# A change to a kernel

A Trainium2 kernel in raw Bass. Each change is traced through the code before it is run; then its result is given, and at the end why.

## The inputs

From the reference program:

~~~python
D_MODEL = 1024
BATCH = 1
SEQ = 512
DEPTH = 1
DEC_BATCH = 8
DEC_SEQ = 4
PAST_LEN = 2048
PAGE_SIZE = 128
HEAD_DIM = 64
RWKV_HEADS = D_MODEL // (2 * HEAD_DIM)
C_A = RWKV_HEADS * HEAD_DIM
R_DECAY = 32
R_ICLR = 32
R_GATE = 96
RW_IN = 3 * C_A + R_DECAY + R_ICLR + R_GATE
NSA_HEADS = D_MODEL // (2 * HEAD_DIM)
NSA_KV_HEADS = 2
NSA_GROUP = NSA_HEADS // NSA_KV_HEADS
C_B = NSA_HEADS * HEAD_DIM
KV_W = 2 * NSA_KV_HEADS * HEAD_DIM
CMP_LEN = 32
CMP_STRIDE = 16
CMP_RATIO = CMP_LEN // CMP_STRIDE
CMP_HIDDEN = HEAD_DIM
SEL_BLOCK = 64
N_SEL = 16
WINDOW = 512
Q_BLOCK = 64
OFF_Q = RW_IN
OFF_KVC = OFF_Q + C_B
OFF_KVS = OFF_KVC + KV_W
OFF_KVW = OFF_KVS + KV_W
OFF_NG = OFF_KVW + KV_W
OFF_MG = OFF_NG + 3 * NSA_HEADS
N_IN = OFF_MG + 2 * D_MODEL
N_GROUPS = 4
EXPERTS_PER_GROUP = 8
N_EXPERTS = N_GROUPS * EXPERTS_PER_GROUP
TOP_K = 2
D_EXPERT = D_MODEL // 2
MOE_BLOCK = 128
RMS_EPS = 1e-6
GN_EPS = 64e-5
NEG_INF = -1e30
FORCE_SCORE = 1e6
F32 = jnp.float32
~~~

The reference program's inputs, by name, type and shape:

~~~text
x_prompt: float32 [1, 512, 1024]
x_sample: float32 [8, 4, 1024]
cache_cmp_kv: float32 [1, 160, 128, 2, 2, 64]
cache_slc_kv: float32 [1, 160, 128, 2, 2, 64]
cache_win_kv: float32 [1, 8, 512, 2, 2, 64]
state_wkv: float32 [1, 8, 8, 64, 64]
state_shift: float32 [1, 8, 1696]
page_table: int32 [8, 16]
norm1: float32 [1, 1024]
w_in: float32 [1, 1024, 5048]
mu_shift: float32 [1, 1696]
w0: float32 [1, 512]
w_decay_up: float32 [1, 32, 512]
a0: float32 [1, 512]
w_iclr_up: float32 [1, 32, 512]
w_gate_up: float32 [1, 96, 512]
k_k: float32 [1, 512]
k_a: float32 [1, 512]
r_k: float32 [1, 8, 64]
ln_x_w: float32 [1, 512]
ln_x_b: float32 [1, 512]
q_norm: float32 [1, 64]
kc_norm: float32 [1, 64]
ks_norm: float32 [1, 64]
kw_norm: float32 [1, 64]
cmp_pe_k: float32 [1, 32, 64]
cmp_w1_k: float32 [1, 32, 64, 64]
cmp_b1_k: float32 [1, 64]
cmp_w2_k: float32 [1, 64, 64]
cmp_pe_v: float32 [1, 32, 64]
cmp_w1_v: float32 [1, 32, 64, 64]
cmp_b1_v: float32 [1, 64]
cmp_w2_v: float32 [1, 64, 64]
w_branch_a: float32 [1, 512, 1024]
w_branch_b: float32 [1, 512, 1024]
w_out: float32 [1, 1024, 1024]
norm2: float32 [1, 1024]
w_route_group: float32 [1, 1024, 4]
b_route_group: float32 [1, 4]
w_route_expert: float32 [1, 1024, 32]
b_route_expert: float32 [1, 32]
w_exp_gate: float32 [1, 32, 1024, 512]
w_exp_up: float32 [1, 32, 1024, 512]
w_exp_down: float32 [1, 32, 512, 1024]
~~~

## The kernel

This version passes the check below. Parts that the changes do not touch are left out, as marked.

~~~python
from contextlib import ExitStack
import concourse.bass as bass
from concourse import mybir
import numpy as np
F32 = mybir.dt.float32
F32R = mybir.dt.float32r
I32 = mybir.dt.int32
U32 = mybir.dt.uint32
ALU = mybir.AluOpType
ACT = mybir.ActivationFunctionType
AX_X = mybir.AxisListType.X
P = 128
D = 1024
KC = D // P
# ... lines 15 to 18 left out
HD = 64
# ... lines 20 to 22 left out
TP = NCH * CH
LV = 5
PAGE, NPAGES, PAST = 128, 16, 2048
NKC_P = (TPR - 32) // 16 + 1
NKC_S = (PAST + TS - 32) // 16 + 1
NSB = -(-(PAST + TS) // HD)
HR = 128
# ... lines 30 to 35 stand in the diff
def shape_constants():
    c = {}
    p = np.arange(P)
    c["ident"] = np.eye(P)
    c["blockones"] = (p[:, None] // HD == p[None, :] // HD)
# ... lines 41 to 93 left out
        self.eng, self.sem, self.n = eng, sem, 0
# ... lines 95 to 102 left out
def project_inputs(nc, io, PS, sem, cst, z):
    with ExitStack() as ctx:
        def t(name, shape, dt=F32):
            return ctx.enter_context(nc.sbuf_tensor(name, shape, dt))
# ... lines 107 to 137 left out
        root_in, root_out = sem("p1_root_in"), sem("p1_root_out")
# ... lines 139 to 145 left out
        with nc.Block() as block:
            @block.sync
            def _(sp):
# ... lines 149 to 152 left out
                for s in range(len(slabs)):
# ... lines 154 to 159 left out
                    sp.dma_start(w[:, s % NW, :, 0:wd], io["w_in"][s]).then_inc(w_ready[s % NW], 16)
# ... lines 161 to 214 left out
            def _(act):
                act.wait_ge(x_in, 16)
                for c in range(KC):
                    nc.scalar.activation(sq[:, c, :], xT[:, c, :], ACT.Square).then_inc(squared, 1)
                act.wait_ge(root_in, 1)
                nc.scalar.activation(rstd[:], rstd[:], ACT.Sqrt).then_inc(root_out, 1)
                def root(k):
                    m, nh = tok_units[k][3], 8 if tok_units[k][1] == "q" else 2
                    act.wait_ge(root_in, k + 2)
                    nc.scalar.activation(ssh[0:m, 0:nh], ssh[0:m, 0:nh], ACT.Sqrt).then_inc(root_out, 1)
                act.wait_ge(zeroed, 1)
                for i, (s, kind, a, m, b) in enumerate(units):
                    if kind == "T":
                        if i % 2 == 0:
                            act.wait_ge(mm_done, i + 1)
                            nc.scalar.activation(two(z[0:m, b, 0:T]), unit_psum(i), ACT.Copy).then_inc(evac_act, 1)
# ... lines 231 to 235 left out
                    if kind == "kvwg":
                        nc.scalar.activation(gate[0:m, k % NEV, :], unit_psum(i)[:, 256:280], ACT.Sigmoid).then_inc(gated, 1)
                        nc.scalar.activation(ev[0:m, k % NEV, 0:256], unit_psum(i)[:, 0:256], ACT.Copy).then_inc(evac_act, 1)
                    else:
                        nc.scalar.activation(ev[0:m, k % NEV, :], unit_psum(i), ACT.Copy).then_inc(evac_act, 1)
# ... lines 241 to 244 left out
            def _(dve):
                link = Chain(dve, dchain)
                dve.wait_ge(sumsq, 1)
                link(nc.vector.tensor_scalar(rstd[:], PS[:, 3072:3072 + T], 1.0 / D, RMS_EPS, ALU.mult, ALU.add))
                dve.sem_inc(root_in, 1)
                dve.wait_ge(root_out, 1)
                link(nc.vector.reciprocal(rstd[:], rstd[:]))
# ... lines 252 to 254 left out
                    nc.vector.scalar_tensor_tensor(out=hT[:, c, :], in0=xT[:, c, :], scalar=io["P"]("norm1", c),
                                                   in1=rstd[:], op0=ALU.mult, op1=ALU.mult).then_inc(h_ready, 1)
# ... lines 257 to 261 left out
                for k, (s, kind, i, m, width) in enumerate(tok_units):
# ... lines 263 to 268 left out
                    link(nc.vector.tensor_scalar(ssh[0:m, 0:nh], ssh[0:m, 0:nh], 1.0 / HD, RMS_EPS, ALU.mult, ALU.add))
                    dve.sem_inc(root_in, 1)
                    dve.wait_ge(root_out, k + 2)
                    link(nc.vector.reciprocal(ssh[0:m, 0:nh], ssh[0:m, 0:nh]))
# ... lines 273 to 275 left out
def rwkv(nc, io, PS, sem, cst, z):
    Pm = io["P"]
    with ExitStack() as ctx:
        def t(name, shape, dt=F32):
            return ctx.enter_context(nc.sbuf_tensor(name, shape, dt))
# ... lines 281 to 326 left out
        root_in, root_out = sem("r_root_in"), sem("r_root_out")
# ... lines 328 to 359 left out
        with nc.Block() as block:
# ... lines 361 to 378 left out
            def _(dve):
# ... lines 380 to 416 left out
                for c in range(4):
                    dve.wait_ge(kk_mm, c + 1)
                    link(V.tensor_scalar(kka[:, c, 0:T], wide(c), 1e-24, None, ALU.max))
                    dve.sem_inc(root_in, 1)
                    dve.wait_ge(root_out, c + 1)
# ... lines 422 to 519 left out
                dve.sem_inc(root_in, 1)
                dve.wait_ge(root_out, 5)
# ... lines 522 to 531 left out
            def _(act):
# ... lines 533 to 539 left out
                for c in range(4):
# ... lines 541 to 545 left out
                    A(g_[:, c, 0:T], wide(3 * c + 2), ACT.Copy).then_inc(lora_out, 1)
                for c in range(4):
                    act.wait_ge(root_in, c + 1)
                    A(kka[:, c, 0:T], kka[:, c, 0:T], ACT.Sqrt).then_inc(root_out, 1)
# ... lines 550 to 558 left out
                def level(c, l):
                    act.wait_ge(x_mm, c * LV + l + 1)
                    A(parity(X[:, :, xl(l)], l, 0), packed(psX, l), ACT.Copy).then_inc(x_out, 1)
                for c in range(-1, NCH):
                    if c < NCH - 1:
                        if c + 1 == NCH - 1:
                            act.wait_ge(s_init, 1)
                            act.wait_ge(sat_mm, 1)
                            A(SAT[:, :, :, 0:TSM], psSAT[:, :, :, 0:TSM], ACT.Copy).then_inc(sat_out, 1)
                        act.wait_ge(gram, c + 2)
                        A(tok[(c + 1) % 2], psTok, ACT.Copy).then_inc(tok_out, 1)
                    if c >= 0:
                        act.wait_ge(u0_mm, c + 1)
                        A(U0[:], psU0, ACT.Copy).then_inc(u0_out, 1)
# ... lines 573 to 575 left out
                        A(U[:], psU, ACT.Copy).then_inc(u_out, 1)
                    if c < NCH - 1:
                        level(c + 1, 0)
                    if c >= 0:
                        act.wait_ge(y_mm, c + 1)
                        A(Yt[:, c], psY, ACT.Copy).then_inc(y_out, 1)
# ... lines 582 to 584 left out
                act.wait_ge(root_in, 5)
                A(st2[:], st2[:], ACT.Sqrt).then_inc(root_out, 1)
# ... lines 587 to 729 left out
def load_pages(eng, table, dst, pool, half, arrived):
    for b in range(4):
        with eng.Fori(0, NPAGES // 4) as i:
            pages = [eng.value_load(table[0:1, bass.ds(4 * i + ((4 * half + b) * NPAGES + j), 1)], min_val=0,
                                    max_val=pool.shape[0] - 1) for j in range(4)]
            for j, page in enumerate(pages):
                src = pool[bass.ds(page, 1)].rearrange("a p k t -> p (a k) t")
                eng.dma_start(dst(b, 4 * i + j), src).then_inc(arrived, 16)
def compress(nc, io, PS, sem, cst, table, kcT_p, vc_p, kcT_s, vc_s):
    with ExitStack() as ctx:
        def t(name, shape, dt=F32):
            return ctx.enter_context(nc.sbuf_tensor(name, shape, dt))
# ... lines 742 to 745 left out
        rows = t("c_rows", [P, 4, 256])
# ... lines 747 to 752 left out
        ss = t("c_ss", [P, 8])
        kdup = t("c_kdup", [P, 2, 2, HD])
        w_in, rows_in, pages = sem("c_w_in"), sem("c_rows_in"), [sem("c_pages0"), sem("c_pages1")]
# ... lines 756 to 758 left out
        kc_mm, kc_out, root_in, root_out = sem("c_kc_mm"), sem("c_kc_out"), sem("c_root_in"), sem("c_root_out")
        normed, kT_mm, kT_out, dchain = sem("c_normed"), sem("c_kT_mm"), sem("c_kT_out"), sem("c_dchain")
        ins = [(NKC_P, 1), (4 * NKC_S, 4), (4 * NKC_S, 4)]
        with nc.Block() as block:
# ... lines 763 to 771 left out
            def _(pool):
# ... lines 773 to 775 left out
                for g in range(2):
                    h = slice(64 * g, 64 * g + 64)
                    pool.dma_start(w1[h, :, :, h], io["cmp_w1"]).then_inc(w_in, 16)
                    pool.dma_start(w2[h, :, h], io["cmp_w2"]).then_inc(w_in, 16)
                    pool.dma_start(pe2[h], io["cmp_pe"]).then_inc(w_in, 16)
                pool.dma_start(gain[:], io["kc_gain"]).then_inc(w_in, 16)
            @block.tensor
            def _(pe):
# ... lines 784 to 790 left out
                pe.wait_ge(w_in, 112)
# ... lines 792 to 833 left out
            def _(act):
                A = nc.scalar.activation
                act.wait_ge(tr_mm, 1)
                A(cTp[:], PS[:, 0:1024].rearrange("p (k t) -> p k t", k=2), ACT.Copy).then_inc(tr_out, 1)
                act.wait_ge(bias_out, 1)
                for r, (n, nb) in enumerate(ins):
# ... lines 840 to 846 left out
                    act.wait_ge(root_in, r + 1)
                    A(ss[0:nk, 0:2 * nb], ss[0:nk, 0:2 * nb], ACT.Sqrt).then_inc(root_out, 1)
            @block.vector
            def _(dve):
# ... lines 851 to 857 left out
                dve.wait_ge(w_in, 112)
                for r, (n, nb) in enumerate(ins):
# ... lines 860 to 873 left out
                    dve.sem_inc(root_in, 1)
                    dve.wait_ge(root_out, r + 1)
# ... lines 876 to 894 left out
def prompt_attention(nc, io, PS, sem, cst, kcT_p, vc_p, table, kv, wkv):
    with ExitStack() as ctx:
        def t(name, shape, dt=F32):
            return ctx.enter_context(nc.sbuf_tensor(name, shape, dt))
# ... lines 899 to 929 left out
        with nc.Block() as block:
# ... lines 931 to 954 left out
            def _(pe):
                M, X = nc.tensor.matmul, nc.tensor.transpose
                pe.wait_ge(rows_in, n_in)
                for j in range(8):
                    o = 512 * j
                    for i in range(4):
                        src = qrow[:, i, j * P:j * P + P] if j < 4 else \
# ... lines 962 to 994 left out
                def turn(u):
                    i, hh = units[u]
                    pe.wait_ge(exped, u + 1)
                    if u:
                        pe.wait_ge(pT_act, u)
                        pe.wait_ge(pT_dve, u)
                    for br in range(2):
                        for j in range(i + 1):
                            last = X(psP(br)[:, j * P:j * P + P], E[:, u % 2, br, j * P:j * P + P], cst["ident"])
                    last.then_inc(pT_mm, 1)
                def values(u):
# ... lines 1006 to 1016 left out
                    if hh == 7:
# ... lines 1018 to 1022 left out
                        for c in range(4):
                            last = X(psP(0)[:, c * P:c * P + P], ob[:, i, c * P:c * P + P], cst["ident"])
                        last.then_inc(ob_mm, 1)
                        pe.wait_ge(ob_out, i + 1)
                for k in range(N + 2):
                    if k < N:
                        scores(k)
                    if 1 <= k <= N:
                        turn(k - 1)
# ... lines 1032 to 1034 left out
            def _(dve):
# ... lines 1036 to 1047 left out
                for par in range(2):
                    src = PS[:, 512 * par:512 * par + 16 * NKC_P].rearrange("p (u n) -> p u n", n=NKC_P)
                    link(V.tensor_tensor(tiles(Ec[:, par]), tiles(src), neg, ALU.add))
# ... lines 1051 to 1058 left out
                link(V.reciprocal(cs[:], cs[:]))
                for par in range(2):
                    c3 = cs[:, par].rearrange("p (i h) -> p i h", i=4)
                    link(V.tensor_tensor(c3, c3, gate[:, :, 0, par:8:2], ALU.mult))
# ... lines 1063 to 1080 left out
                def weigh(u):
# ... lines 1082 to 1084 left out
                    link(V.reciprocal(c, sm[:, u % 2, :]))
# ... lines 1086 to 1108 left out
            def _(act):
                A = nc.scalar.activation
                def ob_copy(i):
                    act.wait_ge(ob_mm, i + 1)
                    nc.scalar.activation(obT[:, :, i * P:i * P + P], psP(0).rearrange("p (c t) -> p c t", c=4),
                                         ACT.Copy).then_inc(ob_out, 1)
                for j in range(0, 8, 2):
                    act.wait_ge(tr_mm, j + 1)
                    dst = qT[:, j, :] if j < 4 else kT[:, (j - 4) // 2, (j - 4) % 2, :]
                    A(dst, PS[:, 512 * j:512 * j + 512], ACT.Copy).then_inc(tr_out, 1)
                act.wait_ge(c_in, 1)
                A(Ec[:], Ec[:], ACT.Exp, scale=0.125).then_inc(c_exp, 1)
                for i in (0, 2):
                    act.wait_ge(cT_mm, i + 1)
                    A(pcT[0:NKC_P, i], PS[0:NKC_P, 1024 * i:1024 * i + 1024].rearrange("p (h t) -> p h t", h=8), ACT.Copy
                      ).then_inc(cT_out, 1)
                for k in range(N + 1):
                    if k < N:
# ... lines 1127 to 1132 left out
                        for br in range(2):
                            last = A(E[:, k % 2, br, 0:n], psS(k, br)[:, 0:n], ACT.Exp, bias=mx[:, k % 2, br:br + 1],
                                     scale=0.125, accum_out=sm[:, k % 2, br:br + 1])
                        last.then_inc(exped, 1)
                    if k >= 1:
# ... lines 1138 to 1142 left out
                        A(pT[:, u % 2, 0, 0:P * (i + 1)], psP(0)[:, 0:P * (i + 1)], ACT.Copy).then_inc(pT_act, 1)
# ... lines 1144 to 1146 left out
def sample_attention(nc, io, PS, sem, cst, kcT_s, vc_s, table, kv_first, wkv):
    with ExitStack() as ctx:
        def t(name, shape, dt=F32):
            return ctx.enter_context(nc.sbuf_tensor(name, shape, dt))
# ... lines 1151 to 1177 left out
        WINB, MISC, OB = 2560, 3072, 3584
        turns = [5, 5, 5, 5, 2]
        with nc.Block() as block:
            @block.sync
            def _(sp):
# ... lines 1183 to 1186 left out
                load_pages(sp, table, lambda b, i: kvs[1][:, b, bass.ds(i, 1)].rearrange("p a k t -> p (a k) t"),
# ... lines 1188 to 1195 left out
            def _(pe):
                M, X = nc.tensor.matmul, nc.tensor.transpose
                id32 = cst["ident"][0:TSM, 0:TSM]
# ... lines 1199 to 1205 left out
                for hf in range(2):
# ... lines 1207 to 1230 left out
                    X(PS[0:NKC_S, MISC:MISC + P], Ec[:, 0:NKC_S], cst["ident"]).then_inc(pc_mm, 1)
# ... lines 1232 to 1238 left out
                    for rnd, n in enumerate(turns):
# ... lines 1240 to 1243 left out
                        for j in range(n):
                            if rnd == 4:
                                src, w = ((Es, PAST), (Ew, 512))[j]
                                last = X(PS[0:TSM, o + j * P:o + j * P + P], src[:, w:w + TSM], cst["ident"])
                            else:
                                src = Es[:, k * P:k * P + P] if k < 16 else Ew[:, (k - 16) * P:(k - 15) * P]
                                last = X(PS[:, o + j * P:o + j * P + P], src, cst["ident"])
# ... lines 1251 to 1267 left out
                    X(PS[0:HD, MISC + 256:MISC + 384], o64[:], cst["ident"]).then_inc(back_mm, 1)
            @block.scalar
            def _(act):
                A = nc.scalar.activation
                for hf in range(2):
                    act.wait_ge(cexp_in, hf + 1)
                    A(Ec[:, 0:NKC_S], Ec[:, 0:NKC_S], ACT.Exp, bias=mx[:, 0:1], scale=0.125,
                      accum_out=sm[:, 0:1]).then_inc(cexp_out, 1)
                    act.wait_ge(e_in, hf + 1)
                    A(Es[:], Es[:], ACT.Exp, bias=mx[:, 1:2], scale=0.125, accum_out=sm[:, 1:2])
                    A(Ew[:], Ew[:], ACT.Exp, bias=mx[:, 2:3], scale=0.125, accum_out=sm[:, 2:3]).then_inc(e_out, 1)
            @block.vector
            def _(dve):
# ... lines 1281 to 1284 left out
                for hh in range(8):
                    g, par = hh // 4, hh % 2
                    src = PS[64 * par:64 * par + 64, 32 * (hh // 2):32 * (hh // 2) + 32]
                    link(V.tensor_copy(Q[64 * g:64 * g + 64, :, g * 16 + hh % 4 * 4:g * 16 + hh % 4 * 4 + 4],
                                       src.rearrange("p (b t) -> p b t", t=TS)))
                link(V.tensor_copy(nT[:], PS[:, 128:192].rearrange("p (k t) -> p k t", k=2)))
                dve.sem_inc(prep_out, 1)
                for hf in range(2):
# ... lines 1293 to 1305 left out
                    link(V.reciprocal(sm[:, 0:1], sm[:, 0:1]))
# ... lines 1307 to 1342 left out
                    link(V.reciprocal(sm[:, 1:3], sm[:, 1:3]))
# ... lines 1344 to 1353 left out
                    dve.wait_ge(back_mm, hf + 1)
                    src = PS[0:HD, MISC + 256:MISC + 384].rearrange("p (b c a t) -> p a c b t", b=4, c=4, a=2)
                    for par in range(2):
                        for c in range(4):
# ... lines 1358 to 1364 stand in the diff
        x1 = t("m_x1", [P, 5, D])
        hT = t("m_hT", [P, KC, T])
        oT = t("m_oT", [P, 2, 4, T])
        wg = t("m_wg", [P, 2, 2, KC, P])
# ... lines 1369 to 1378 stand in the diff
        h2T = hT
        gl, g8, gi = t("m_gl", [P, 5, 8]), t("m_g8", [P, 5, 8]), t("m_gi", [P, 5, 8], U32)
        gf, em = t("m_gf", [P, 5, 1]), t("m_em", [P, 5, NE])
        e8, ei, ef = t("m_e8", [P, 5, 8]), t("m_ei", [P, 5, 8], U32), t("m_ef", [P, 5, 2])
# ... lines 1383 to 1390 left out
        ins, small_in = sem("m_ins"), sem("m_small_in")
        wg_in, wo_in = [sem("m_wg_in0"), sem("m_wg_in1")], sem("m_wo_in")
        gates_mm, sig_out, merged = sem("m_gates_mm"), sem("m_sig_out"), sem("m_merged")
        out_mm, x1_ready = sem("m_out_mm"), sem("m_x1_ready")
        sq_out, root_in, root_out = sem("m_sq_out"), sem("m_root_in"), sem("m_root_out")
        h2_ready, h2T_mm, h2T_out, h2_stored = sem("m_h2_ready"), sem("m_h2T_mm"), sem("m_h2T_out"), sem("m_h2_stored")
# ... lines 1397 to 1402 stand in the diff
            return PS[:, 2048 * n + 512 * k:2048 * n + 512 * k + TH]
        with nc.Block() as block:
            @block.sync
            def _(sp):
                sp.dma_start(hT[:], io["h_dram"]).then_inc(ins, 16)
                sp.dma_start(oT[:, 0], io["oa_dram"]).then_inc(ins, 16)
                sp.dma_start(oT[:, 1], io["ob_dram"]).then_inc(ins, 16)
                for j in range(KC):
                    if j >= 2:
                        sp.wait_ge(gates_mm, 2 * j - 2)
                    for k in range(2):
# ... lines 1414 to 1430 stand in the diff
                pool.dma_start(wr[:], io["w_route"]).then_inc(small_in, 16)
                pool.dma_start(br[:], io["b_route"]).then_inc(small_in, 16)
                for i in range(5):
                    pool.dma_start(x1[0:rows[i], i, :], io["x"][i * P:i * P + rows[i], :]).then_inc(small_in, 16)
# ... lines 1435 to 1439 left out
                for i in range(5):
                    for k in range(2):
                        pool.indirect_dma_start(io["slots_dram"],
                                                bass.IndirectOffsetOnAxis(ap=addri[0:rows[i], i, k:k + 1], axis=0),
# ... lines 1444 to 1446 left out
            def _(pe):
                M = nc.tensor.matmul
                pe.wait_ge(ins, 48)
                for j in range(KC):
                    pe.wait_ge(wg_in[j % 2], 64 * (j // 2 + 1))
                    for n in range(2):
# ... lines 1453 to 1455 left out
                        for k in range(2):
                            for c in range(KC):
                                M(gate_ps(k, n), wg[:, j % 2, k, c, :], hT[:, c, ns], start=(c == 0), stop=(c == KC - 1))
                            for c in range(4):
                                last = M(gate_ps(2 + k, n), wb[:, j % 2, k, c, :], oT[:, k, c, ns],
# ... lines 1461 to 1491 stand in the diff
                        M(PS[0:rows[i], 3584 + 32 * i:3616 + 32 * i],
                          cst["ones"][0:rows[i2], 0:rows[i]] if i2 < i else cst["before"][0:rows[i2], 0:rows[i]],
                          ohs[0:rows[i2], i2, :], start=(i2 == 0), stop=(i2 == i))
                for i in range(5):
# ... lines 1496 to 1499 left out
            def _(act):
                A = nc.scalar.activation
                for u in range(2 * KC):
                    n = u % 2
                    act.wait_ge(gates_mm, u + 1)
                    if u >= 2:
# ... lines 1506 to 1522 stand in the diff
            @block.vector
            def _(dve):
                link = Chain(dve, dchain)
                V = nc.vector
                link(V.memset(ss[:], 1.0))
                link(V.memset(gl[:], NEG))
                link(V.memset(lg[:], 0.0))
                for u in range(2 * KC):
                    j, n = u // 2, u % 2
                    dve.wait_ge(sig_out, u + 1)
                    ps = PS[:, 2048 * n + 1024:2048 * n + 2048].rearrange("p (k t) -> p k t", k=2)[:, :, 0:TH]
# ... lines 1534 to 1558 stand in the diff
                link(V.tensor_copy(gl[:, :, 0:4], lg[:, :, 0:4]))
                for i in range(5):
                    link(V.max(g8[:, i, :], gl[:, i, :]))
                    link(V.max_index(gi[:, i, :], g8[:, i, :], gl[:, i, :]))
                link(V.tensor_copy(gf[:], gi[:, :, 0:1]))
# ... lines 1564 to 1580 left out
                link(V.reciprocal(gs[:], gs[:]))
                link(V.tensor_scalar(wk[:, :, 0:1], dd[:], 1.0, None, ALU.add))
                link(V.reciprocal(wk[:, :, 0:1], wk[:, :, 0:1]))
                link(V.tensor_tensor(wk[:, :, 0:1], wk[:, :, 0:1], gs[:].unsqueeze(2), ALU.mult))
                link(V.tensor_tensor(wk[:, :, 1:2], wk[:, :, 0:1], dd[:], ALU.mult))
# ... lines 1586 to 1614 left out
                                     cst["iota_o"].unsqueeze(2).to_broadcast([P, NOV, NE]), ALU.is_le))
                link(V.reduce_sum(ovs[:], ov[:], AX_X))
                link(V.tensor_scalar(ovs[:], ovs[:], float(NE - 1), None, ALU.min))
                link(V.tensor_copy(ids[:, NE:NBLK], ovs[:]))
# ... lines 1619 to 1632 stand in the diff
        xs = t("e_xs", [P, 2, KC, 2 * CAP], F32R)
        hs = t("e_hs", [P, FC, 2 * CAP], F32R)
        g_lo, u_lo, y_lo = t("e_g_lo", [CAP, DE]), t("e_u_lo", [CAP, DE]), t("e_y_lo", [CAP, D])
        g, u = t("e_g", [CAP, DE]), t("e_u", [CAP, DE])
        ye = t("e_ye", [CAP, 2, D])
# ... lines 1638 to 1641 left out
        w_in = [sem(f"e_w_in{k}") for k in range(6)]
        hi_done, lo_done = sem("e_hi_done"), sem("e_lo_done")
# ... lines 1644 to 1659 left out
                with eng.If(j < over):
                    body(j)
        with nc.Block() as block:
            @block.sync
# ... lines 1664 to 1677 stand in the diff
                each_overflow(sp, lambda j: load(sp.value_load(ids[0:1, bass.ds(j + NE, 1)], min_val=0, max_val=NE - 1),
                                                 j + NE))
            @block.gpsimd
            def _(pool):
# ... lines 1682 to 1688 left out
                def gather(n, b, count):
                    nc.gpsimd.tensor_copy(gi[:, b:b + 1], toks[:, bass.ds(n, 1)]).then_inc(idx_ready, 1)
                    wait(idx_ready, count)
                    pool.indirect_dma_start(xe[:, b, :], None, io["h2_dram"],
                                            bass.IndirectOffsetOnAxis(ap=gi[:, b:b + 1], axis=0),
                                            bounds_check=T - 1, oob_is_err=False).then_inc(x_in[b], 16)
                def scatter(n, b, count):
                    nc.gpsimd.tensor_copy(si[:, b:b + 1], slots[:, bass.ds(n, 1)]).then_inc(idx_ready, 1)
                    wait(idx_ready, count)
                    pool.indirect_dma_start(io["y2_dram"], bass.IndirectOffsetOnAxis(ap=si[:, b:b + 1], axis=0),
# ... lines 1699 to 1720 left out
            def _(pe):
                M, X = nc.tensor.matmul, nc.tensor.transpose
                def rows_in(n, b, arrivals, first=False):
# ... lines 1724 to 1727 left out
                    for c in range(KC):
                        last = X(psX[:, c, :], xe[:, b, c:D:KC], cst["ident"][0:CAP, 0:CAP])
# ... lines 1730 to 1736 left out
                def gate(n, b, first=False):
                    pe.wait_ge(xl_done, n + 1)
                    pe.wait_ge(lo_done, 6 * n + 2)
                    if not first:
                        pe.wait_ge(g_out, n)
                    product(psG, xs[:, b], 0, KC, DE).then_inc(gate_mm, 1)
                def up(n, b, first=False):
                    pe.wait_ge(lo_done, 6 * n + 4)
                    if not first:
                        pe.wait_ge(u_out, n)
                    product(psU, xs[:, b], 1, KC, DE).then_inc(up_mm, 1)
                def hidden(n, first=False):
# ... lines 1749 to 1752 left out
                    for c in range(FC):
                        last = X(psH[:, c, :], g[:, c:DE:FC], cst["ident"][0:CAP, 0:CAP])
                    last.then_inc(h_mm, 1)
                def down(n, first=False):
                    pe.wait_ge(hl_done, n + 1)
                    pe.wait_ge(lo_done, 6 * n + 6)
                    if not first:
                        pe.wait_ge(y_out, n)
                    for hf in range(2):
                        last = product(psY[:, 512 * hf:512 * hf + 512], hs, 2, FC, D, 512 * hf)
# ... lines 1763 to 1801 left out
            def _(act):
                A = nc.scalar.activation
                def split(n, k, first=False):
                    act.wait_ge(w_in[k], 16 * n + 16)
                    if not first:
                        act.wait_ge(freed[k // 2], n)
                    o = (k % 2) * HW
                    A(hi[k // 2][:, o:o + HW], raw[k][:], ACT.Copy).then_inc(hi_done, 1)
                def rows_hi(n, b, first=False):
# ... lines 1811 to 1813 left out
                    A(xs[:, b, :, top], psX, ACT.Copy).then_inc(xh_done, 1)
                def halves_out(n, first=False):
# ... lines 1816 to 1818 left out
                    A(g_lo[:], psG[low], ACT.Copy).then_inc(g_lo_out, 1)
# ... lines 1820 to 1822 left out
                    A(u_lo[:], psU[low], ACT.Copy).then_inc(u_lo_out, 1)
                    act.wait_ge(g_out, n + 1)
                    A(g[:], g[:], ACT.Silu).then_inc(silu_out, 1)
                def hidden_hi(n, first=False):
# ... lines 1827 to 1829 left out
                    A(hs[:, :, top], psH, ACT.Copy).then_inc(hh_done, 1)
                def y_low(n, first=False):
# ... lines 1832 to 1834 left out
                    A(y_lo[:], psY[low], ACT.Copy).then_inc(y_lo_out, 1)
# ... lines 1836 to 1870 left out
            def _(dve):
                V = nc.vector
                def rest(n, k):
                    dve.wait_ge(hi_done, 6 * n + (k + 1))
                    o = (k % 2) * HW
                    V.tensor_tensor(lo[k // 2][:, o:o + HW], raw[k][:], hi[k // 2][:, o:o + HW].bitcast(F32),
                                    ALU.subtract).then_inc(lo_done, 1)
                def rows_lo(n, b):
                    dve.wait_ge(xh_done, n + 1)
                    V.tensor_tensor(xs[:, b, :, low], psX, xs[:, b, :, top].bitcast(F32), ALU.subtract).then_inc(xl_done, 1)
# ... lines 1881 to 1938 left out
def combine(nc, io, PS, sem, wk):
    with ExitStack() as ctx:
        y2 = ctx.enter_context(nc.sbuf_tensor("f_y2", [P, 5, 2, D], F32))
        x1 = ctx.enter_context(nc.sbuf_tensor("f_x1", [P, 5, D], F32))
        y_in, done, stored = [sem(f"f_y_in{i}") for i in range(5)], sem("f_done"), sem("f_stored")
        rows = [min(P, T - i * P) for i in range(5)]
        with nc.Block() as block:
            @block.sync
            def _(sp):
                for i in range(5):
                    sp.dma_start(x1[0:rows[i], i], io["x1_dram"][0:rows[i], i]).then_inc(y_in[i], 16)
                    sp.dma_start(y2[0:rows[i], i], io["y2_dram"][2 * i * P:2 * (i * P + rows[i]), :].rearrange(
                        "(p k) n -> p k n", k=2)).then_inc(y_in[i], 16)
                for i in range(5):
                    sp.wait_ge(done, 2 * i + 2)
                    sp.dma_start(io["y"][i * P:i * P + rows[i], :], x1[0:rows[i], i, :]).then_inc(stored, 16)
                sp.wait_ge(stored, 80)
            @block.vector
            def _(dve):
                for i in range(5):
                    r = rows[i]
                    dve.wait_ge(y_in[i], 32)
                    for k in range(2):
                        nc.vector.scalar_tensor_tensor(out=x1[0:r, i, :], in0=y2[0:r, i, k, :], scalar=wk[0:r, i, k:k + 1],
                                                       in1=x1[0:r, i, :], op0=ALU.mult, op1=ALU.add).then_inc(done, 1)
                        dve.wait_ge(done, 2 * i + k + 1)
def build(nc, io):
    with ExitStack() as ctx:
        def stage(run, *args):
            own = []
            def sem(name):
                own.append(nc.alloc_semaphore(name))
                return own[-1]
            run(nc, io, PS, sem, *args)
            nc.clear_and_free_semaphores(own)
            nc.all_engine_barrier()
        PS = ctx.enter_context(nc.psum_tensor("PS", [P, 4096], F32))
        cst_t = ctx.enter_context(nc.sbuf_tensor("cst", [P, CONSTS.shape[1]], F32))
        par = ctx.enter_context(nc.sbuf_tensor("par", [P, NPAR], F32))
# ... lines 1978 to 1983 left out
        cst = Consts()
        io["par_sb"] = par
        io["P"] = lambda name, c=0: par[:, PAR_AT[name][0] + c:PAR_AT[name][0] + c + 1]
        with nc.sbuf_tensor("z", [P, 14, TP], F32) as z:
            stage(project_inputs, cst, z)
            stage(rwkv, cst, z)
        with ExitStack() as c2:
            kcT_p = c2.enter_context(nc.sbuf_tensor("kcT_p", [P, 2, NKC_P], F32))
            vc_p = c2.enter_context(nc.sbuf_tensor("vc_p", [32, P], F32))
            kcT_s = c2.enter_context(nc.sbuf_tensor("kcT_s", [P, NB, NKC_S], F32))
            vc_s = c2.enter_context(nc.sbuf_tensor("vc_s", [P, NB, P], F32))
            table = c2.enter_context(nc.sbuf_tensor("table", [1, NB * NPAGES], I32))
            stage(compress, cst, table, kcT_p, vc_p, kcT_s, vc_s)
            kv = c2.enter_context(nc.sbuf_tensor("kv", [P, 4, NPAGES, 2, PAGE], F32))
            wkv = c2.enter_context(nc.sbuf_tensor("wkv", [P, 4, 4, 2, P], F32))
# ... lines 1999 to 2006 stand in the diff
def low_rank(v):
    lead = v.shape[:-1]
    o = np.zeros(lead + (14, P), v.dtype)
    o[..., 0:12, :] = v[..., 0:1536].reshape(lead + (12, P))
# ... lines 2011 to 2015 left out
def kernel(**inputs):
# ... lines 2017 to 2021 left out
    arrays, io = {}, {}
# ... lines 2023 to 2025 left out
        io[name] = nc.dram_tensor("in_" + name, a.shape, mybir.dt.from_np(a.dtype), kind="ExternalInput").ap()
    def take(name, shape):
        io[name] = nc.dram_tensor("out_" + name, shape, F32, kind="ExternalOutput").ap()
    def scratch(name, shape, dt=F32):
        io[name] = nc.dram_tensor("scratch_" + name, shape, dt, kind="Internal").ap()
    tokens = np.concatenate([w["x_prompt"].reshape(TPR, D), w["x_sample"].reshape(TSM, D)], 0)
# ... lines 2032 to 2039 left out
    wi, cuts = w["w_in"], [(0, 512), (512, 1024), (1024, 1536), (1536, 1696), (1696, 2208), (2208, 2720), (2720, 3000)]
    for i, (a, b) in enumerate(cuts):
        give(f"w_in{i}", slab(wi[:, a:b]))
    io["w_in"] = [io[f"w_in{i}"] for i in range(len(cuts))]
# ... lines 2044 to 2053 left out
    take("y", (T, D))
# ... lines 2055 to 2061 left out
    scratch("h2_dram", (T, D))
    scratch("y2_dram", (2 * T, D))
    scratch("slots_dram", (CAP * NBLK, 1), I32)
    scratch("ids_dram", (1, NBLK + 1), I32)
    scratch("x1_dram", (P, 5, D))
# ... lines 2067 to 2079 left out
    give("w_out", w["w_out"].reshape(KC, P, 2, D // 2).transpose(2, 1, 0, 3))
    give("norm2_rows", np.broadcast_to(w["norm2"][None], (P, D)))
    give("w_route", slab(np.concatenate([w["w_route_group"], w["w_route_expert"]], 1)))
    give("b_route", np.broadcast_to(np.concatenate([w["b_route_group"], w["b_route_expert"]])[None], (P, 36)))
    for k in ("w_exp_gate", "w_exp_up", "w_exp_down"):
# ... lines 2085 to 2090 left out
    (cp, cs), (sp, ss), (wp, ws) = rows(o["kvc"]), rows(o["kvs"]), rows(o["kvw"])
# ... lines 2092 to 2095 left out
    return (o["y"][0:TPR].reshape(1, TPR, D), o["y"][TPR:].reshape(NB, TS, D), cp, sp, wp, wkv_p, sh[None, 0:1],
            cs, ss, o["win_s"].reshape(1, NB, 512, 2, 2, HD), wkv_s, sh[None, 1:])
~~~

## The check

Each version is built for the chip and then run in the instruction-level simulator with its race detector on. The run must end, and the outputs must be finite and agree with the reference within bounds. A version can fail by a data race, a semaphore race, a deadlock, NaN or inf, wrong values, a read of memory that it has not written, or a refusal by the build. The simulator fills memory that was never written with NaN and refuses most reads of bytes that still belong to an earlier tile.

## Change 1, to the kernel above

~~~diff
--- before.py
+++ after.py
@@ -30,6 +30,7 @@
 NE, CAP = 32, 64
 NOV = (2 * T - 1) // CAP
 NBLK = NE + NOV
+HW = D * (D // 2) // P // 2
 NEG = -1e30
 RMS_EPS, GN_EPS = 1e-6, 64e-5
 DECAY = -float(np.exp(-0.5))
@@ -1358,7 +1359,7 @@
                             dst = obT[64 * par:64 * par + 64, c, 16 * hf:16 * hf + 16].rearrange("p (b t) -> p b t", t=TS)
                             link(V.tensor_copy(dst, src[:, par, c]))
                     dve.sem_inc(back_out, 1)
-def merge_and_route(nc, io, PS, sem, cst, wk):
+def merge_and_route(nc, io, PS, sem, cst, wk, raw):
     with ExitStack() as ctx:
         def t(name, shape, dt=F32, c=ctx):
             return c.enter_context(nc.sbuf_tensor(name, shape, dt))
@@ -1369,10 +1370,10 @@
         wb = t("m_wb", [P, 2, 2, 4, P])
         mT = t("m_mT", [P, KC, T])
         sg = t("m_sg", [P, 2, 2, TH])
-        wo = t("m_wo", [P, KC, D // 2])
+        wo = t("m_wo", [P, 2, KC, D // 2])
         ss = t("m_ss", [P, 5])
         n2 = t("m_n2", [P, D])
-        h2 = t("m_h2", [P, D])
+        h2 = oT[:].rearrange("p a b n -> p (a b n)")[:, 0:4 * D].rearrange("p (i n) -> p i n", i=4)
         wr = t("m_wr", [P, KC, 36])
         br = t("m_br", [P, 36])
         lg = t("m_lg", [P, 5, 36])
@@ -1397,6 +1398,7 @@
         lg_mm, lg_out = sem("m_lg_mm"), sem("m_lg_out")
         exp_in, exp_out = sem("m_exp_in"), sem("m_exp_out")
         oh_ready, rank_mm, addr_ready, big_ready = sem("m_oh_ready"), sem("m_rank_mm"), sem("m_addr_ready"), sem("m_big_ready")
+        raw_in, first_stored = sem("m_raw_in"), sem("m_first_stored")
         filled, scattered, ids_out, dchain = sem("m_filled"), sem("m_scattered"), sem("m_ids_out"), sem("m_dchain")
         rows = [min(P, T - i * P) for i in range(5)]
         def gate_ps(k, n):
@@ -1414,17 +1416,20 @@
                         sp.dma_start(wg[:, j % 2, k], io["w_gates"][k, j]).then_inc(wg_in[j % 2], 16)
                         sp.dma_start(wb[:, j % 2, k], io["w_branch"][k, j]).then_inc(wg_in[j % 2], 16)
                 for hf in range(2):
-                    if hf:
-                        sp.wait_ge(out_mm, 5)
-                    sp.dma_start(wo[:], io["w_out"][hf]).then_inc(wo_in, 16)
+                    sp.dma_start(wo[:, hf], io["w_out"][hf]).then_inc(wo_in, 16)
+                for k in range(6):
+                    sp.dma_start(raw[k][:], expert_half(io, k, 0)).then_inc(raw_in, 16)
                 for i in range(5):
                     sp.wait_ge(h2_ready, i + 1)
-                    sp.dma_start(io["h2_dram"][i * P:i * P + rows[i], :], h2[0:rows[i], :]).then_inc(h2_stored, 16)
+                    sp.dma_start(io["h2_dram"][i * P:i * P + rows[i], :], h2[0:rows[i], i % 4]
+                                 ).then_inc(h2_stored if i else first_stored, 16)
                 for i in range(5):
                     sp.dma_start(io["x1_dram"][0:rows[i], i, :], x1[0:rows[i], i, :]).then_inc(h2_stored, 16)
                 sp.wait_ge(ids_out, 1)
                 sp.dma_start(io["ids_dram"], ids[0:1, :]).then_inc(h2_stored, 16)
-                sp.wait_ge(h2_stored, 16 * 11)
+                sp.wait_ge(first_stored, 16)
+                sp.wait_ge(h2_stored, 16 * 10)
+                sp.wait_ge(raw_in, 16 * 6)
             @block.gpsimd
             def _(pool):
                 pool.dma_start(n2[:], io["norm2_rows"]).then_inc(small_in, 16)
@@ -1461,31 +1466,38 @@
                                          start=(c == 0), stop=(c == 3))
                         last.then_inc(gates_mm, 1)
                 pe.wait_ge(merged, 2 * KC)
-                for hf in range(2):
-                    pe.wait_ge(wo_in, 16 * (hf + 1))
-                    for i in range(5):
-                        n = 5 * hf + i
+                pe.wait_ge(wo_in, 32)
+                pe.wait_ge(small_in, 16 * 8)
+                def project(i):
+                    for hf in range(2):
+                        n = 2 * i + hf
                         if n >= 4:
                             pe.wait_ge(x1_ready, n - 3)
                         for c in range(KC):
                             last = M(PS[0:rows[i], 512 * (n % 4):512 * (n % 4) + 512], mT[:, c, i * P:i * P + rows[i]],
-                                     wo[:, c, :], start=(c == 0), stop=(c == KC - 1))
+                                     wo[:, hf, c, :], start=(c == 0), stop=(c == KC - 1))
                         last.then_inc(out_mm, 1)
-                pe.wait_ge(small_in, 16 * 8)
-                for i in range(5):
+                def turn(i):
                     pe.wait_ge(h2_ready, i + 1)
                     if i:
                         pe.wait_ge(h2T_out, i)
                     for c in range(KC):
-                        last = nc.tensor.transpose(PS[:, 2048 + c * P:2048 + c * P + rows[i]], h2[0:rows[i], c * P:c * P + P],
-                                                   cst["ident"][0:rows[i], 0:rows[i]])
+                        last = nc.tensor.transpose(PS[:, 2048 + c * P:2048 + c * P + rows[i]],
+                                                   h2[0:rows[i], i % 4, c * P:c * P + P], cst["ident"][0:rows[i], 0:rows[i]])
                     last.then_inc(h2T_mm, 1)
-                pe.wait_ge(h2T_out, 5)
-                for i in range(5):
+                def logits(i):
+                    pe.wait_ge(h2T_out, i + 1)
                     for c in range(KC):
                         last = M(PS[0:rows[i], 3072 + 64 * i:3072 + 64 * i + 36], h2T[:, c, i * P:i * P + rows[i]],
                                  wr[:, c, :], start=(c == 0), stop=(c == KC - 1))
-                last.then_inc(lg_mm, 1)
+                    last.then_inc(lg_mm, 1)
+                for i in range(7):
+                    if i < 5:
+                        project(i)
+                    if 1 <= i <= 5:
+                        turn(i - 1)
+                    if i >= 2:
+                        logits(i - 2)
                 pe.wait_ge(oh_ready, 1)
                 for i in range(5):
                     for i2 in range(i + 1):
@@ -1506,17 +1518,21 @@
                         act.wait_ge(merged, u - 1)
                     A(sg[:, n], PS[:, 2048 * n:2048 * n + 1024].rearrange("p (k t) -> p k t", k=2)[:, :, 0:TH],
                       ACT.Sigmoid).then_inc(sig_out, 1)
-                act.wait_ge(root_in, 1)
-                for i in range(5):
-                    r = rows[i]
-                    A(h2[0:r, :], x1[0:r, i, :], ACT.Square, accum_out=ss[0:r, i:i + 1]).then_inc(sq_out, 1)
-                    act.wait_ge(sq_out, i + 1)
-                act.wait_ge(root_in, 2)
-                A(ss[:], ss[:], ACT.Sqrt).then_inc(root_out, 1)
-                for i in range(5):
-                    act.wait_ge(h2T_mm, i + 1)
-                    A(h2T[:, :, i * P:i * P + rows[i]],
-                      PS[:, 2048:3072].rearrange("p (c t) -> p c t", c=KC)[:, :, 0:rows[i]], ACT.Copy).then_inc(h2T_out, 1)
+                for i in range(6):
+                    if i < 5:
+                        r = rows[i]
+                        act.wait_ge(x1_ready, 2 * i + 2)
+                        if i == 4:
+                            act.wait_ge(first_stored, 16)
+                            act.wait_ge(h2T_mm, 1)
+                        A(h2[0:r, i % 4], x1[0:r, i, :], ACT.Square, accum_out=ss[0:r, i:i + 1]).then_inc(sq_out, 1)
+                        act.wait_ge(root_in, i + 1)
+                        A(ss[:, i:i + 1], ss[:, i:i + 1], ACT.Sqrt).then_inc(root_out, 1)
+                    if i:
+                        j = i - 1
+                        act.wait_ge(h2T_mm, j + 1)
+                        A(h2T[:, :, j * P:j * P + rows[j]],
+                          PS[:, 2048:3072].rearrange("p (c t) -> p c t", c=KC)[:, :, 0:rows[j]], ACT.Copy).then_inc(h2T_out, 1)
                 act.wait_ge(exp_in, 1)
                 A(ge[:], ge[:], ACT.Exp)
                 A(dd[:], dd[:], ACT.Exp).then_inc(exp_out, 1)
@@ -1534,25 +1550,20 @@
                     link(V.tensor_tensor(sg[:, n], sg[:, n], ps, ALU.mult))
                     V.tensor_tensor(mT[:, j, n * TH:n * TH + TH], sg[:, n, 0], sg[:, n, 1], ALU.add).then_inc(merged, 1)
                 dve.wait_ge(small_in, 16 * 8)
-                for n in range(10):
-                    hf, i = n // 5, n % 5
-                    dve.wait_ge(out_mm, n + 1)
-                    xs = x1[0:rows[i], i, 512 * hf:512 * hf + 512]
-                    V.tensor_tensor(xs, xs, PS[0:rows[i], 512 * (n % 4):512 * (n % 4) + 512], ALU.add).then_inc(x1_ready, 1)
-                dve.wait_ge(x1_ready, 10)
-                dve.sem_inc(root_in, 1)
-                dve.wait_ge(sq_out, 5)
-                link(V.tensor_scalar(ss[:], ss[:], 1.0 / D, RMS_EPS, ALU.mult, ALU.add))
-                dve.sem_inc(root_in, 1)
-                dve.wait_ge(root_out, 1)
-                link(V.reciprocal(ss[:], ss[:]))
                 for i in range(5):
-                    if i:
-                        dve.wait_ge(h2T_mm, i)
-                        dve.wait_ge(h2_stored, 16 * i)
-                    V.scalar_tensor_tensor(out=h2[0:rows[i], :], in0=x1[0:rows[i], i, :], scalar=ss[0:rows[i], i:i + 1],
+                    for hf in range(2):
+                        n = 2 * i + hf
+                        dve.wait_ge(out_mm, n + 1)
+                        xs = x1[0:rows[i], i, 512 * hf:512 * hf + 512]
+                        V.tensor_tensor(xs, xs, PS[0:rows[i], 512 * (n % 4):512 * (n % 4) + 512], ALU.add).then_inc(x1_ready, 1)
+                    dve.wait_ge(sq_out, i + 1)
+                    link(V.tensor_scalar(ss[:, i:i + 1], ss[:, i:i + 1], 1.0 / D, RMS_EPS, ALU.mult, ALU.add))
+                    dve.sem_inc(root_in, 1)
+                    dve.wait_ge(root_out, i + 1)
+                    link(V.reciprocal(ss[:, i:i + 1], ss[:, i:i + 1]))
+                    V.scalar_tensor_tensor(out=h2[0:rows[i], i % 4], in0=x1[0:rows[i], i, :], scalar=ss[0:rows[i], i:i + 1],
                                            in1=n2[0:rows[i], :], op0=ALU.mult, op1=ALU.mult).then_inc(h2_ready, 1)
-                dve.wait_ge(lg_mm, 1)
+                dve.wait_ge(lg_mm, 5)
                 for i in range(5):
                     link(V.tensor_tensor(lg[0:rows[i], i, :], PS[0:rows[i], 3072 + 64 * i:3072 + 64 * i + 36],
                                          br[0:rows[i], :], ALU.add))
@@ -1619,14 +1630,16 @@
                 link(V.tensor_copy(ids[:, 0:NE], cst["iota_e"]))
                 link(V.tensor_copy(ids[:, NBLK:NBLK + 1], inc[:, NE - 1:NE]))
                 dve.sem_inc(ids_out, 1)
-def experts(nc, io, PS, sem, cst):
+def expert_half(io, k, e):
+    src = io[("w_exp_gate", "w_exp_up", "w_exp_down")[k // 2]]
+    src = src[bass.ds(e, 1)].rearrange("a (p c) n -> p (a c n)", p=P)
+    return src[:, (k % 2) * HW:(k % 2) * HW + HW]
+def experts(nc, io, PS, sem, cst, raw):
     with ExitStack() as ctx:
         def t(name, shape, dt=F32):
             return ctx.enter_context(nc.sbuf_tensor(name, shape, dt))
         DE = D // 2
         FC = DE // P
-        HW = KC * DE // 2
-        raw = [t(f"e_raw{k}", [P, HW]) for k in range(6)]
         hi = [t(f"e_hi{m}", [P, 2 * HW], F32R) for m in range(3)]
         lo = [t(f"e_lo{m}", [P, 2 * HW], F32R) for m in range(3)]
         xe = t("e_xe", [CAP, 2, D])
@@ -1664,14 +1677,12 @@
             def _(sp):
                 sp.dma_start(ids[:], io["ids_dram"]).then_inc(tables_in, 16)
                 sp.dma_start(slots[:], io["slots_dram"].rearrange("(p n) a -> p (n a)", n=NBLK)).then_inc(tables_in, 16)
-                def load(e, n, first=False):
+                def load(e, n):
                     for k in range(6):
-                        src = io[("w_exp_gate", "w_exp_up", "w_exp_down")[k // 2]]
-                        src = src[bass.ds(e, 1)].rearrange("a (p c) n -> p (a c n)", p=P)
-                        if not first:
-                            sp.wait_ge(lo_done, 6 * n + (k - 5))
-                        sp.dma_start(raw[k][:], src[:, (k % 2) * HW:(k % 2) * HW + HW]).then_inc(w_in[k], 16)
-                load(0, 0, True)
+                        sp.wait_ge(lo_done, 6 * n + (k - 5))
+                        sp.dma_start(raw[k][:], expert_half(io, k, e)).then_inc(w_in[k], 16)
+                for k in range(6):
+                    sp.sem_inc(w_in[k], 16)
                 with sp.Fori(1, NE) as n:
                     load(n, n)
                 sp.wait_ge(tables_in, 32)
@@ -1999,8 +2010,10 @@
             stage(prompt_attention, cst, kcT_p, vc_p, table, kv, wkv)
             stage(sample_attention, cst, kcT_s, vc_s, table, kv, wkv)
         wk = ctx.enter_context(nc.sbuf_tensor("wk", [P, 5, 2], F32))
-        stage(merge_and_route, cst, wk)
-        stage(experts, cst)
+        with ExitStack() as c3:
+            raw = [c3.enter_context(nc.sbuf_tensor(f"raw{k}", [P, HW], F32)) for k in range(6)]
+            stage(merge_and_route, cst, wk, raw)
+            stage(experts, cst, raw)
         stage(combine, wk)
 def chan(v, cols):
     return np.ascontiguousarray(v.reshape(cols, P).T)
~~~

### Trace

1. Hunks in order.
- Global `HW`.
- `merge_and_route` takes `raw`.
- `wo` gains a half axis, and `h2` becomes a four-slot view of `oT`.
- New semaphores `raw_in` and `first_stored`.
- SP loads both `wo` halves and six `raw` halves, and splits the store counts.
- PE interleaves `project`, `turn` and `logits`.
- ACT does Square, Sqrt and the h2T copy per row tile.
- DVE does the residual add, root and scale per row tile, and `lg_mm` now counts to 5.
- `expert_half` is factored out, `experts` takes `raw`, and SP replaces `load(0, 0, True)` by `sp.sem_inc(w_in[k], 16)`.
- `build` allocates `raw` around both stages.

2. Sizes. T = 512 + 8*4 = 544, so rows are 128, 128, 128, 128, 32 and TH = 272. `HW` = 1024*512/128/2 = 2048, and the old `KC * DE // 2` = 8*512/2 = 2048. `oT` holds 2*4*544 = 4352 floats per partition, and the view takes `[:, 0:4 * D]` = 4096. It fits, and the flattened dims are contiguous, so each slot `h2[0:r, i % 4]` is a plain 1024-float row.

3. Does `h2` overwrite `oT` while the branch matmuls still read it? The first write is ACT Square i=0 behind `act.wait_ge(x1_ready, 2)`. DVE raises that after `out_mm` 1 and 2, and PE issues those matmuls after all gate and branch matmuls. By the Trainium skill's TensorE page, matmuls complete in program order, so the branch reads are over. The `oT` loads were waited by `pe.wait_ge(ins, 48)`. Likewise `h2T = hT` is written only after `h2T_mm`, past the last gate read.

4. Slot reuse in `h2`. Only i=4 returns to slot 0. Slot 0 has two readers: PE `turn(0)`, signalled by `h2T_mm` 1, and the i=0 store, signalled by `first_stored` 16. ACT waits on both before Square i=4, and DVE writes after `sq_out` 5. The old DVE waits on `h2T_mm` and `h2_stored` are thus replaced. `first_stored` has exactly one DMA, so its 16 is a full landing; a shared counter with several stores in flight would not have given that.

5. Store totals. `h2_stored` receives four h2 stores, five x1 stores and one ids store: 10, matching `16 * 10`. `first_stored` reaches 16 and `raw_in` reaches 96; SP waits on all three before the block ends, so no DMA is left at the clear. The x1 stores follow `h2_ready` 5, when every x1 add is done.

6. Weights for the output projection. Both `wo[:, hf]` loads go to disjoint halves with no earlier reader, and `pe.wait_ge(wo_in, 32)` asks for both in full. `small_in` gets n2, wr, br and five x1 loads, 8*16, as waited by PE and DVE.

7. The PE/DVE/ACT ring, by hand for deadlock.
- PE: project(0) gives n=0,1 and project(1) gives n=2,3, without waits; `out_mm` reaches 4.
- DVE i=0 uses `out_mm` 1,2, giving `x1_ready` 2. ACT squares, `sq_out` 1; DVE `root_in` 1; ACT `root_out` 1; DVE `h2_ready` 1. PE turn(0) gives `h2T_mm` 1.
- ACT i=1 needs `x1_ready` 4 from `out_mm` 4, already there; after Sqrt it copies j=0, `h2T_out` 1.
- PE trip 2: project(2), n=4,5, needs `x1_ready` 1,2; turn(1) needs `h2_ready` 2 and `h2T_out` 1; logits(0) needs `h2T_out` 1. All are supplied.
- PE trip 4: project(4), n=8,9, needs `x1_ready` 5,6; turn(3) needs `h2_ready` 4 and `h2T_out` 3. ACT trip 3 gives the latter after `h2T_mm` 3 from turn(2), which PE issued in trip 3.
- ACT trip 4 needs `x1_ready` 10, supplied after project(4), plus step 4's counts. It then copies j=3 after turn(3), `h2T_out` 4. PE turn(4) needs that and `h2_ready` 5. ACT trip 5 copies j=4 and logits(4) sees 5.
The ring drains. SP's first h2 store waits only on `h2_ready` 1 and sits behind loads that need nothing later.

8. PSUM. project uses banks 0-3 with n % 4; n=4 rewrites bank 0 after `x1_ready` 1, and n=9 rewrites bank 1 after `x1_ready` 6, with n=5 read. turn uses banks 4-5 and waits `h2T_out` i for ACT's read of the previous tile. logits uses bank 6, columns 3072 + 64*i, up to 3364. Could a later `start` harm an earlier logits group in that bank? Per the Trainium skill's PSUM page `first_mm` clears bits, not data, and each group closes before the next opens, so finished sums stay. DVE reads bank 6 only at `lg_mm` 5. The gate banks were freed by `merged` 16.

9. The statistics. `ss` is memset to 1.0, so the unused 96 rows of column 4 hold finite values. The removed ACT wait on `sq_out` is covered: Sqrt waits `root_in` i+1, which DVE raises after `sq_out` i+1 and a linked `tensor_scalar`. DVE's own read of x1 in `scalar_tensor_tensor` follows `sq_out`, which ACT raised after `x1_ready` 2i+2. The reciprocal is linked before its result serves as scalar, so the stale pointer-scalar hazard of the VectorE page does not arise, provided `Chain` waits as its name suggests; its body is left out.

10. Logits reads. `logits(i)` reads columns i*128 of `h2T` at `h2T_out` i+1; ACT writes only later columns at that moment. `wr` is covered by `small_in`.

11. Expert weights. Does anyone read `raw` before it is written? The six DMAs fill `[P, 2048]` each from expert 0 through `expert_half(io, k, 0)`, the same source slices as the removed load. `raw_in` 96 is waited, then the stage's barrier comes. In `experts`, ACT's `act.wait_ge(w_in[k], 16 * n + 16)` at n=0 is met by `sp.sem_inc(w_in[k], 16)`. Could the DMA of n=1 meet it instead? That DMA waits `lo_done` 6 + k - 5 = k + 1, which follows ACT's split 0 of half k, hence after the wait; no mix is possible. At n=31 the wait is `lo_done` 186 + k - 5, with w_in at 512: 16 from SP plus 31 loads. The overflow calls pass two arguments, matching the new signature. Whether the builder objects to an engine increment of 16 on a DMA semaphore is not shown.

12. Space. Merge's printed large tensors: x1 20480, hT, oT and mT 17408 each, wg 16384, wb 8192, sg 4352, wo 32768, n2 4096, wr 1152, others about 2.3 KiB, near 142 KB; raw adds 49152, giving about 191 KB against roughly 213 KB usable. `cst`, `par` and several small tensors are left out, so the total cannot be formed; about 22 KB remain for them. The experts stage already carried 186368 bytes of large tensors beside the same constants, so the new peak is only a few KB above it plus small tables.

13. Weighing. No printed line yields a fault. The riskiest new access is ACT's Square for i=4 into slot 0 of `h2`, closed by `act.wait_ge(first_stored, 16)` and `act.wait_ge(h2T_mm, 1)`. The residual doubts are space and the 16-wide `sem_inc`, both a build refusal. The forecast is a pass.

Verdict before the run: it passes the check (chance of passing: 84 in 100).

### Result

The version passed the check.

## Why change 1 passed

A near version failed with a semaphore race:

~~~text
SemaphoreRace: Activation (I-9938) waits for semaphore $116 m_h2_stored >= 16, which can be met by SP (I-9189) (incremented it to 16) and also by SP (I-9195) (incremented it to 64): on hardware the wait may pass after either.
~~~

From that version to this one:

~~~diff
--- before.py
+++ after.py
@@ -1399,5 +1399,5 @@
         exp_in, exp_out = sem("m_exp_in"), sem("m_exp_out")
         oh_ready, rank_mm, addr_ready, big_ready = sem("m_oh_ready"), sem("m_rank_mm"), sem("m_addr_ready"), sem("m_big_ready")
-        raw_in = sem("m_raw_in")
+        raw_in, first_stored = sem("m_raw_in"), sem("m_first_stored")
         filled, scattered, ids_out, dchain = sem("m_filled"), sem("m_scattered"), sem("m_ids_out"), sem("m_dchain")
         rows = [min(P, T - i * P) for i in range(5)]
@@ -1422,10 +1422,12 @@
                 for i in range(5):
                     sp.wait_ge(h2_ready, i + 1)
-                    sp.dma_start(io["h2_dram"][i * P:i * P + rows[i], :], h2[0:rows[i], i % 4]).then_inc(h2_stored, 16)
+                    sp.dma_start(io["h2_dram"][i * P:i * P + rows[i], :], h2[0:rows[i], i % 4]
+                                 ).then_inc(h2_stored if i else first_stored, 16)
                 for i in range(5):
                     sp.dma_start(io["x1_dram"][0:rows[i], i, :], x1[0:rows[i], i, :]).then_inc(h2_stored, 16)
                 sp.wait_ge(ids_out, 1)
                 sp.dma_start(io["ids_dram"], ids[0:1, :]).then_inc(h2_stored, 16)
-                sp.wait_ge(h2_stored, 16 * 11)
+                sp.wait_ge(first_stored, 16)
+                sp.wait_ge(h2_stored, 16 * 10)
                 sp.wait_ge(raw_in, 16 * 6)
             @block.gpsimd
@@ -1522,5 +1524,5 @@
                         act.wait_ge(x1_ready, 2 * i + 2)
                         if i == 4:
-                            act.wait_ge(h2_stored, 16)
+                            act.wait_ge(first_stored, 16)
                             act.wait_ge(h2T_mm, 1)
                         A(h2[0:r, i % 4], x1[0:r, i, :], ACT.Square, accum_out=ss[0:r, i:i + 1]).then_inc(sq_out, 1)
~~~

The place most likely to break is the reuse of slot 0 of `h2`. Tiles 0 to 3 take slots 0 to 3, and `i % 4` sends tile 4 back to slot 0, which the first store to `h2_dram` may still be reading. `act.wait_ge(first_stored, 16)` guards the overwrite. Only the i=0 store increments that semaphore, because of `h2_stored if i else first_stored`, so 16 means that this store has landed in full.

The near version waited `act.wait_ge(h2_stored, 16)`. Before tile 4 is written, SP can have four stores in flight on that semaphore. The message names SP increments to 16 and to 64, likely the first and the fourth store. The rule is in the message and in the Trainium skill's DMA page: a DMA's 16 is made of engine completions, and two DMAs in flight together on one semaphore can fill a count before the earlier one lands. The totals follow: `first_stored` 16, `h2_stored` 160 for ten DMAs.

The kernel before the change also waited on a shared `h2_stored`, but with one `h2` buffer: `dve.wait_ge(h2_stored, 16 * i)` came before each new tile, so no second h2 store was in flight at that wait.

PE's read of slot 0 is closed by `act.wait_ge(h2T_mm, 1)`.

The trace in hindsight. The forecast was right. Step 4 decided it: it found that only i=4 returns to slot 0, that `first_stored` belongs to one DMA, and that "a shared counter with several stores in flight would not have given that", which is the near version's fault. Steps 5, 7, 8 and 11 recount correctly, among them 10 stores, column 3364 and 512 on `w_in`. Step 9 rested on `Chain`, whose body is left out, and step 12 on tensors left out; step 11 left open whether the builder accepts an increment of 16 by `sp.sem_inc(w_in[k], 16)`. The pass settles those doubts for this build and the simulator, and a run on the chip is not run.

To carry over. When a change turns one store buffer into several slots, check that each wait for one particular store uses a semaphore that no store beyond those the wait counts can increment unless that increment is ordered after the wait or after the increments the wait counts, or waits for the full total of all the stores on it.
